# Rebalancing of the projection phase, buffer placement for V and x quarters, and finer stepping of the group norms

A Trainium2 kernel in Tile, reviewed for correctness before it was run.

## The reference

~~~python
import math
import jax, jax.numpy as jnp
from jax import lax
import numpy as np
D_MODEL = 1024
BATCH = 1
SEQ = 1024
DEPTH = 1
DEC_BATCH = 8
DEC_SEQ = 16
PAST_LEN = 1024
CHUNK = 64
N_PAST_CHUNKS = 8
BAND = (N_PAST_CHUNKS + 1) * CHUNK
HEAD_DIM = 64
ATT_W = D_MODEL // 2
N_HEADS = ATT_W // HEAD_DIM
CONV_CH = D_MODEL - ATT_W
N_CONV_GROUPS = CONV_CH // HEAD_DIM
MIX_W = ATT_W + CONV_CH
PROJ_W = 3 * ATT_W + 3 * CONV_CH
CONV_W = 3
REL_CLIP = 128
D_FF = ((8 * D_MODEL // 3 + 127) // 128) * 128
EPS = 1e-6
NEG_INF = -1e30
SCALE = HEAD_DIM ** -0.5
kernel_name = "hybrid_streaming_encoder_step"
def rmsnorm(x, g):
    xf = x.astype(jnp.float32)
    y = xf * lax.rsqrt(jnp.mean(xf * xf, axis=-1, keepdims=True) + EPS)
    return (y * g.astype(jnp.float32)).astype(x.dtype)
def group_rmsnorm(x, g, groups):
    shp = x.shape
    xf = x.astype(jnp.float32).reshape(shp[:-1] + (groups, shp[-1] // groups))
    y = xf * lax.rsqrt(jnp.mean(xf * xf, axis=-1, keepdims=True) + EPS)
    return (y.reshape(shp) * g.astype(jnp.float32)).astype(x.dtype)
def causal_dwconv(u_ext, w):
    T = u_ext.shape[1] - (CONV_W - 1)
    out = w[0] * u_ext[:, 0:T]
    for i in range(1, CONV_W):
        out = out + w[i] * u_ext[:, i:i + T]
    return out
def rel_bias(table, q_off, k_off):
    idx = jnp.clip(q_off[:, None] - k_off[None, :], -REL_CLIP, REL_CLIP) + REL_CLIP
    return table[:, idx]
def band_softmax(qc, kb, vb, bias, mask):
    s = jnp.einsum('bcqhd,bckhd->bchqk', qc, kb).astype(jnp.float32) + bias.astype(jnp.float32)
    s = jnp.where(mask[None, :, None, None, :], s, NEG_INF)
    p = jax.nn.softmax(s, axis=-1).astype(vb.dtype)
    return jnp.einsum('bchqk,bckhd->bcqhd', p, vb)
def chunk_band_attention(q, k, v, table):
    Bn, T, H, Dh = q.shape
    nc = T // CHUNK
    qc = (q * SCALE).reshape(Bn, nc, CHUNK, H, Dh)
    pad = jnp.zeros((Bn, N_PAST_CHUNKS, CHUNK, H, Dh), k.dtype)
    def band(t):
        tp = jnp.concatenate([pad, t.reshape(Bn, nc, CHUNK, H, Dh)], axis=1)
        return jnp.concatenate([tp[:, s:s + nc] for s in range(N_PAST_CHUNKS + 1)], axis=2)
    kb, vb = band(k), band(v)
    k_off = jnp.arange(BAND) - N_PAST_CHUNKS * CHUNK
    bias = rel_bias(table, jnp.arange(CHUNK), k_off)
    slot_ok = (jnp.arange(nc)[:, None] + jnp.arange(N_PAST_CHUNKS + 1)[None, :]) >= N_PAST_CHUNKS
    mask = jnp.repeat(slot_ok, CHUNK, axis=1)
    out = band_softmax(qc, kb, vb, bias, mask)
    return out.reshape(Bn, T, H * Dh)
def cached_band_attention(q, k, v, table, ck, cv):
    Bn, Tn, H, Dh = q.shape
    Lc = ck.shape[1]
    kb = jnp.concatenate([ck, k], axis=1)[:, None]
    vb = jnp.concatenate([cv, v], axis=1)[:, None]
    k_off = jnp.arange(Lc + Tn) - Lc
    bias = rel_bias(table, jnp.arange(Tn), k_off)
    mask = jnp.ones((1, Lc + Tn), dtype=bool)
    out = band_softmax((q * SCALE)[:, None], kb, vb, bias, mask)
    return out.reshape(Bn, Tn, H * Dh)
def trunk_layer(x, attn_fn, conv_hist, ffn_hist, ln1, w_in, rel_table, conv_w, attn_g, conv_g,
                w_out, ln2, w_up, fconv_w, fconv_b, w_down):
    Bn, T, _ = x.shape
    h = rmsnorm(x, ln1)
    proj = h @ w_in
    q = proj[..., 0:ATT_W].reshape(Bn, T, N_HEADS, HEAD_DIM)
    k = proj[..., ATT_W:2 * ATT_W].reshape(Bn, T, N_HEADS, HEAD_DIM)
    v = proj[..., 2 * ATT_W:3 * ATT_W].reshape(Bn, T, N_HEADS, HEAD_DIM)
    o = 3 * ATT_W
    bg = proj[..., o:o + CONV_CH]
    cg = proj[..., o + CONV_CH:o + 2 * CONV_CH]
    hv = proj[..., o + 2 * CONV_CH:o + 3 * CONV_CH]
    att = attn_fn(q, k, v, rel_table)
    u_ext = jnp.concatenate([conv_hist, cg * hv], axis=1)
    z = bg * causal_dwconv(u_ext, conv_w)
    mixed = jnp.concatenate([group_rmsnorm(att, attn_g, N_HEADS),
                             group_rmsnorm(z, conv_g, N_CONV_GROUPS)], axis=-1) @ w_out
    x = x + mixed
    up = rmsnorm(x, ln2) @ w_up
    up_ext = jnp.concatenate([ffn_hist, up], axis=1)
    a = causal_dwconv(up_ext, fconv_w) + fconv_b
    x = x + (jax.nn.silu(a[..., :D_FF]) * a[..., D_FF:]) @ w_down
    return x, k, v, u_ext[:, -(CONV_W - 1):], up_ext[:, -(CONV_W - 1):]
def setup_inputs(seed: int = 0) -> dict:
    key = jax.random.key(seed)
    ks = jax.random.split(key, 24)
    f32 = jnp.float32
    att_cache = min(N_PAST_CHUNKS * CHUNK, PAST_LEN)
    n = lambda i, shape, s: jax.random.normal(ks[i], shape, f32) * s
    return {
        "x_prompt": n(0, (BATCH, SEQ, D_MODEL), 1.0),
        "x_sample": n(1, (DEC_BATCH, DEC_SEQ, D_MODEL), 1.0),
        "cache_attn_k": n(2, (DEPTH, DEC_BATCH, att_cache, N_HEADS, HEAD_DIM), 1.0),
        "cache_attn_v": n(3, (DEPTH, DEC_BATCH, att_cache, N_HEADS, HEAD_DIM), 1.0),
        "state_mix_conv": n(4, (DEPTH, DEC_BATCH, CONV_W - 1, CONV_CH), 1.0),
        "state_ffn_conv": n(5, (DEPTH, DEC_BATCH, CONV_W - 1, 2 * D_FF), 1.0),
        "ln1": 1.0 + n(6, (DEPTH, D_MODEL), 0.02),
        "w_in": n(7, (DEPTH, D_MODEL, PROJ_W), D_MODEL ** -0.5),
        "rel_table": n(8, (DEPTH, N_HEADS, 2 * REL_CLIP + 1), 0.2),
        "conv_w": n(9, (DEPTH, CONV_W, CONV_CH), CONV_W ** -0.5),
        "attn_g": 1.0 + n(10, (DEPTH, ATT_W), 0.02),
        "conv_g": 1.0 + n(11, (DEPTH, CONV_CH), 0.02),
        "w_out": n(12, (DEPTH, MIX_W, D_MODEL), MIX_W ** -0.5),
        "ln2": 1.0 + n(13, (DEPTH, D_MODEL), 0.02),
        "w_up": n(14, (DEPTH, D_MODEL, 2 * D_FF), D_MODEL ** -0.5),
        "fconv_w": n(15, (DEPTH, CONV_W, 2 * D_FF), CONV_W ** -0.5),
        "fconv_b": n(16, (DEPTH, 2 * D_FF), 0.01),
        "w_down": n(17, (DEPTH, D_FF, D_MODEL), D_FF ** -0.5),
        "final_norm": 1.0 + n(18, (D_MODEL,), 0.02),
    }
def reference(x_prompt, x_sample, cache_attn_k, cache_attn_v, state_mix_conv, state_ffn_conv,
              ln1, w_in, rel_table, conv_w, attn_g, conv_g, w_out, ln2, w_up, fconv_w, fconv_b,
              w_down, final_norm):
    Bp, Tp, _ = x_prompt.shape
    keep = min(N_PAST_CHUNKS * CHUNK, Tp)
    xp, xs = x_prompt, x_sample
    kp_l, vp_l, cp_l, fp_l = [], [], [], []
    ks_l, vs_l, cs_l, fs_l = [], [], [], []
    for l in range(DEPTH):
        w = (ln1[l], w_in[l], rel_table[l], conv_w[l], attn_g[l], conv_g[l], w_out[l],
             ln2[l], w_up[l], fconv_w[l], fconv_b[l], w_down[l])
        zc = jnp.zeros((Bp, CONV_W - 1, CONV_CH), xp.dtype)
        zf = jnp.zeros((Bp, CONV_W - 1, 2 * D_FF), xp.dtype)
        xp, kp, vp, cp, fp = trunk_layer(xp, chunk_band_attention, zc, zf, *w)
        kp_l.append(kp[:, Tp - keep:])
        vp_l.append(vp[:, Tp - keep:])
        cp_l.append(cp)
        fp_l.append(fp)
        ck, cv = cache_attn_k[l], cache_attn_v[l]
        samp_attn = lambda q, k, v, t, ck=ck, cv=cv: cached_band_attention(q, k, v, t, ck, cv)
        xs, kk, vv, cs, fs = trunk_layer(xs, samp_attn, state_mix_conv[l], state_ffn_conv[l], *w)
        ks_l.append(kk)
        vs_l.append(vv)
        cs_l.append(cs)
        fs_l.append(fs)
    y_prompt = rmsnorm(xp, final_norm)
    y_sample = rmsnorm(xs, final_norm)
    return (y_prompt, y_sample,
            jnp.stack(kp_l), jnp.stack(vp_l), jnp.stack(cp_l), jnp.stack(fp_l),
            jnp.stack(ks_l), jnp.stack(vs_l), jnp.stack(cs_l), jnp.stack(fs_l))
_first_inputs = setup_inputs
def setup_inputs(seed=0):
    import zlib
    import numpy as np
    out = dict(_first_inputs(seed))
    spreads = {}
    factors = {'attn_g': 4.968, 'conv_g': 5.15, 'ln2': 2.724, 'fconv_b': 8.0, 'final_norm': 2.885}
    for name, (base, spread) in spreads.items():
        noise = np.random.default_rng([zlib.crc32(name.encode()), seed]).standard_normal(out[name].shape)
        drawn = base * np.exp(spread * noise) if base else spread * noise
        out[name] = __import__('jax').numpy.asarray(drawn.astype(out[name].dtype))
    for name, factor in factors.items():
        out[name] = (out[name] * factor).astype(out[name].dtype)
    return out
_narrow_inputs = setup_inputs
def setup_inputs(seed=0):
    out = dict(_narrow_inputs(seed))
    wider = {'attn_g': 3.6, 'conv_g': 3.6, 'ln2': 3.03, 'final_norm': 3.25}
    for name, times in wider.items():
        mean = out[name].mean()
        out[name] = (mean + times * (out[name] - mean)).astype(out[name].dtype)
    return out
_drawn_inputs = setup_inputs
def setup_inputs(seed=0):
    import zlib
    import numpy as np
    out = dict(_drawn_inputs(seed))
    spreads = {}
    factors = {}
    for name, (base, spread) in spreads.items():
        noise = np.random.default_rng([zlib.crc32(name.encode()), seed]).standard_normal(out[name].shape)
        drawn = base * np.exp(spread * noise) if base else spread * noise
        out[name] = __import__('jax').numpy.asarray(drawn.astype(out[name].dtype))
    for name, factor in factors.items():
        out[name] = (out[name] * factor).astype(out[name].dtype)
    return out
~~~

## The kernel before

This version passed the check below.

Parts that the change does not touch are left out, as marked.

~~~python
from collections import deque
from contextlib import ExitStack
import numpy as np
import concourse.bass as bass
import concourse.tile as tile
from concourse import mybir
from concourse._compat import with_exitstack
F32 = mybir.dt.float32
R32 = mybir.dt.float32r
AF = mybir.ActivationFunctionType
ALU = mybir.AluOpType
P = 128
D = 1024
KT = 8
NB = 3
GT = 288
BT = 384
TOK = 1152
SEQ = 1024
NS = 8
TS = 16
NF = 22
PAIRS = 4
PAST = 512
NK = PAST + TS
EXT = 2 + SEQ + NS * (TS + 2)
CV = EXT - 2
EPS = 1e-6
NEG = -1e30
HT = TOK // 2
CH = HT // 2
NT = TOK // P
NCONV = 2
EARLY = 6 * P - HT
C_ID, C_ONE, C_IND, C_SM, C_SC, C_END = 0, 128, 129, 193, 197, 198
# ... lines 36 to 40 left out
def body(ctx: ExitStack, tc: tile.TileContext, A: dict):
    nc = tc.nc
    PSUM = bass.MemoryType.PSUM
    act, vec, pool, pe, sync = nc.scalar, nc.vector, nc.gpsimd, nc.tensor, nc.sync
    cp = ctx.enter_context(tc.tile_pool(name="cp", bufs=1))
    dp = ctx.enter_context(tc.tile_pool(name="dp", bufs=1, space=bass.MemoryType.DRAM))
    qkd = [dp.tile([P, TOK], F32, name=f"qkd{n}", tag=f"qkd{n}") for n in range(2)]
    vd = dp.tile([P, 9 * 256], F32, name="vd", tag="vd")
    zd = [dp.tile([P, TOK], F32, name=f"zd{j}", tag=f"zd{j}") for j in range(4)]
    early = ctx.enter_context(ExitStack())
    wp = early.enter_context(tc.tile_pool(name="wp", bufs=2))
    hp = early.enter_context(tc.tile_pool(name="hp", bufs=5))
    x2d = [dp.tile([P, D], F32, name=f"x2d{t}", tag=f"x2d{t}") for t in range(NT)]
    xnd = [dp.tile([P, 4, TOK], F32, name=f"xnd{n}", tag=f"xnd{n}") for n in range(2)]
    md = [dp.tile([P, TOK], F32, name=f"md{f}", tag=f"md{f}") for f in range(NF)]
    cst = cp.tile([P, C_END], F32, name="cst")
    vecs = cp.tile([P, 16], F32, name="vecs")
    cw = cp.tile([P, 4, 3], F32, name="cw")
    chist = cp.tile([P, 4, NS, 2], F32, name="chist")
    cpst = cp.tile([P, 4, 2], F32, name="cpst")
    RT = cp.tile([P, 9], F32, name="RT")
    ident = cst[:, C_ID : C_ID + P]
    selc = cst[:, C_SC : C_SC + 1]
    allone = cp.tile([P, 32], F32, name="allone")
# ... lines 65 to 68 left out
    def quad(name):
        return pq.tile([P, 1024], F32, tag="q", name=name)
    def bank(name):
        return pa.tile([P, 512], F32, tag="a", name=name)
    def raw_w(src):
        wr = wp.tile([P, 1024], F32, tag="wr", name="wr")
        sync.dma_start(wr, src)
        return wr
    def load_w(src, then=None, wr=None):
        loaded = wr is not None
        wr = wr if loaded else wp.tile([P, 1024], F32, tag="wr", name="wr")
        wh = wp.tile([P, 1024], R32, tag="wh", name="wh")
        wl = wp.tile([P, 1024], R32, tag="wl", name="wl")
# ... lines 82 to 89 left out
    def mm3(ps, lh, ll, rh, rl, start, stop):
        pe.matmul(ps, lh, rh, start=start, stop=False)
        pe.matmul(ps, lh, rl, start=False, stop=False)
        pe.matmul(ps, ll, rh, start=False, stop=stop)
    def wide_mm3(ps, lh, ll, wh, wl, start, stop):
        for l, w, x, y in ((lh, wh, start, False), (lh, wl, False, False), (ll, wh, False, stop)):
            for n in range(2):
# ... lines 97 to 105 left out
    def rsqrt(tp, ve, out=None, npart=P, tag="h", width=BT, bufs=3):
        r = tp.tile([P, width], F32, tag=tag, name="rsr", bufs=bufs)[:npart, : ve.shape[1]]
        t = tp.tile([P, width], F32, tag=tag, name="rst", bufs=bufs)[:npart, : ve.shape[1]]
# ... lines 109 to 115 left out
    def rstd_of(tp, rows, weight, rt, bank):
# ... lines 117 to 120 left out
        ve = tp.tile([P, 9], F32, tag="rv", name="ve", bufs=3)[:, :n]
# ... lines 122 to 125 left out
        for lo in range(0, n, per):
            ps = bank("rb")
            for t in range(lo, lo + per):
                d = tp.tile([P, P], F32, tag="s", name="rd", bufs=4)
                vec.tensor_scalar(d, ident, 0.0, rt[:, t : t + 1], ALU.mult, ALU.add)
                pe.matmul(ps[:, (t - lo) * P : (t - lo + 1) * P], d, ident, start=True, stop=True)
            yield lo // per, ps[:, : per * P]
    def block_rstd(tp, part, sq, rt, bank):
        st = bank("st")
# ... lines 135 to 138 left out
        act.activation(part, st[:, :n], AF.Copy)
        yield
        rows = [part[:, t * P : (t + 1) * P] for t in range(n // P)]
        for got in rstd_of(tp, rows, selc, rt, bank):
            yield got and got[1]
    XH = [hp.tile([P, 4, TOK], R32, tag="H", name=f"XH{i}") for i in range(2)]
    XL = [hp.tile([P, 4, TOK], R32, tag="H", name=f"XL{i}") for i in range(2)]
# ... lines 146 to 149 left out
    def t_sums(raws, c, src, gain=None):
        for k in range(4):
            raw = raws()
            for r, (i, j) in zip(raw, ((0, 0), (0, 1), (1, 0), (1, 1))):
                sync.dma_start(r, src(i, k, slice(j * HT + c.start, j * HT + c.stop)))
            b11, b12, b21, b22 = raw
            if gain is None:
                vec.tensor_tensor(b11, b12, b11, ALU.subtract)
                vec.tensor_tensor(b12, b22, b12, ALU.subtract)
                vec.tensor_tensor(b22, b22, b11, ALU.subtract)
                vec.tensor_tensor(b21, b21, b22, ALU.subtract)
            else:
                g0, g1 = gain[:, k : k + 1], gain[:, 4 + k : 5 + k]
                act.activation(b11, b11, AF.Copy, scale=g0)
                act.activation(b12, b12, AF.Copy, scale=g0)
                vec.tensor_tensor(b11, b12, b11, ALU.subtract)
                vec.scalar_tensor_tensor(b12, b22, g1, b12, ALU.mult, ALU.subtract)
                vec.scalar_tensor_tensor(b22, b22, g1, b11, ALU.mult, ALU.subtract)
                vec.scalar_tensor_tensor(b21, b21, g1, b22, ALU.mult, ALU.subtract)
            for T, r in ((T1, b11), (T3, b12), (T2, b22), (T4, b21)):
                act.activation(T[:, k, c], r, AF.Copy)
                vec.tensor_tensor(T[:, 4 + k, c], r, T[:, k, c].bitcast(F32), ALU.subtract)
            yield
    def halves(t):
        return t.rearrange("p (a c) -> p a c", a=2)
    def evict(dst, ps, hf, plus=None):
        if hf == 0:
            parts = [(halves(dst[:, 2 : 2 + HT]), halves(ps)[:, :, :CH], plus and halves(plus))]
        else:
            smp = dst[:, 2 + SEQ :].rearrange("p (s w) -> p s w", w=TS + 2)[:, :, 2 : TS + 2]
            n = SEQ - HT - CH
            parts = [(dst[:, 2 + HT : 2 + HT + CH], ps[:, :CH], plus and plus[:, :CH])]
            parts.append((dst[:, 2 + HT + CH : 2 + SEQ], ps[:, 512 : 512 + n], plus and plus[:, CH : CH + n]))
            parts.append((smp, like(ps[:, 512 + n : 512 + CH], smp), plus and like(plus[:, CH + n :], smp)))
        for d, p, s in parts:
            if s is None:
                act.activation(d, p, AF.Copy)
            else:
                vec.tensor_tensor(d, p, s, ALU.add)
    def SH(i):
        return HH[0][:, i, HT : HT + 512]
    def SL(i):
        return HL[0][:, i, HT : HT + 512]
    class Pair:
        def __init__(self, f, srcs, w2=None, h1=None):
            self.f = f
            self.w1 = wp.tile([P, 1024], F32, tag="wr", name="w1")
            self.w2 = wp.tile([P, 1024], F32, tag="wh", name="w2") if w2 is None else w2
            self.h1 = h1
            sync.dma_start(self.w1, srcs[0])
            sync.dma_start(self.w2, srcs[1])
            self.a11, self.a12 = self.w1[:, :512], self.w1[:, 512:]
            self.a21, self.a22 = self.w2[:, :512], self.w2[:, 512:]
        def split1(self):
            if self.h1 is None:
                self.h1 = wp.tile([P, 1024], R32, tag="wl", name="h1")
            act.activation(self.h1, self.w1, AF.Copy)
            vec.tensor_tensor(l1, self.w1, self.h1.bitcast(F32), ALU.subtract)
        def sums(self):
            self.r1, self.r2 = (p3.tile([P, HT], F32, tag=t, name=t)[:, :512] for t in ("r1", "r2"))
            vec.tensor_tensor(self.r1, self.a21, self.a22, ALU.add)
            vec.tensor_tensor(self.r2, self.r1, self.a11, ALU.subtract)
        def split_s(self, i):
            raw = self.r2 if i % 2 else self.r1
            if i == 2:
                vec.tensor_tensor(raw, self.a11, self.a21, ALU.subtract)
            if i == 3:
                vec.tensor_tensor(raw, self.a12, raw, ALU.subtract)
            act.activation(SH(i), raw, AF.Copy)
            vec.tensor_tensor(SL(i), raw, SH(i).bitcast(F32), ALU.subtract)
        def split22(self):
            w = wp.tile([P, 1024], R32, tag="wl", name="w22")
            self.h22, self.l22 = w[:, :512], w[:, 512:]
            act.activation(self.h22, self.a22, AF.Copy)
            vec.tensor_tensor(self.l22, self.a22, self.h22.bitcast(F32), ALU.subtract)
    def product(ps, ah, al, bh, bl, start):
        for n in range(2):
            for k in range(4):
# ... lines 228 to 230 left out
                for m, (l, r) in enumerate(((ah, bh), (ah, bl), (al, bh))):
                    pe.matmul(
                        dst,
                        l[:, c],
                        r[:, k, bs],
                        start=start and k == 0 and m == 0,
                        stop=k == 3 and m == 2,
                        skip_group_check=True,
                    )
    def quarter(i, j):
        return HH[i][:, :, j * HT : (j + 1) * HT], HL[i][:, :, j * HT : (j + 1) * HT]
    def hi_lo(T):
        return T[:, :4], T[:, 4:]
    def snap(ps, tag):
        s = p3.tile([P, HT], F32, tag=tag, name="snap")
# ... lines 246 to 248 left out
    def fast_pair(p, nxt, kind):
        new, evict, ready, gate, spare = kind
        a, ext = quad("A"), {}
        product(a, p.h1[:, :512], l1[:, :512], *quarter(0, 0), True)
        after, gate_prev = tail
        after()
        s1 = snap(a, "sa")
        bb = quad("B")
        product(bb, p.h1[:, 512:], l1[:, 512:], *quarter(1, 0), True)
        gate_prev()
        eg = new(p.f, 0)
        evict(eg, bb, 0, s1)
        if nxt:
            nxt.split1()
        product(a, SH(1), SL(1), *hi_lo(T2), False)
        s2 = snap(a, "sb")
        if nxt:
            nxt.sums()
            nxt.split_s(1)
        else:
            spare(0)
        c = quad("C")
        product(c, SH(0), SL(0), *hi_lo(T1), True)
        s5 = snap(c, "sa")
        if nxt:
            nxt.split_s(0)
        else:
            spare(1)
        product(a, SH(2), SL(2), *hi_lo(T3), False)
        ev = new(p.f, 1)
        evict(ev, a, 1, s5)
        if nxt:
            nxt.split_s(2)
        product(c, SH(3), SL(3), *quarter(1, 1), False)
        evict(eg, c, 1, s2)
        if nxt:
            nxt.split_s(3)
        else:
            spare(2)
        ga = ready(p.f, 0, eg)
        if not nxt:
            spare(3)
        product(a, p.h22, p.l22, *hi_lo(T4), False)
        if nxt:
            nxt.split22()
        va = []
        def after():
            evict(ev, a, 0)
            va.append(ready(p.f, 1, ev))
        tail[:] = after, lambda: gate(p.f, ga, va[0])
    with ExitStack() as s2:
        RB = s2.enter_context(tc.tile_pool(name="rb", bufs=1)).tile([P, TOK], F32, name="RB")
        s1 = s2.enter_context(ExitStack())
        p3 = s1.enter_context(tc.tile_pool(name="p1", bufs=1, reuse_waits="tile"))
        spst = s1.enter_context(ExitStack())
        pa = spst.enter_context(tc.tile_pool(name="pa0", bufs=4, space=PSUM, reuse_waits="tile"))
        pst = spst.enter_context(tc.tile_pool(name="pst0", bufs=1, space=PSUM, reuse_waits="tile"))
        def big(dt=F32, name="t"):
            return p2.tile([P, EXT], dt, tag="t", name=name, bufs=4)
        def small(name, dt=F32):
            return p2.tile([P, BT], dt, tag="h", name=name, bufs=3)
        def scrap(name):
            return p2.tile([P, P], F32, tag="s", name=name, bufs=4)
        def half(name):
            return p2.tile([P, 9 * 256], F32, tag="V2", name=name, bufs=2)
        def x_tiles(tag):
            t = p3.tile([P, 8, HT], F32, tag=tag, name="xr").rearrange("p a b -> p (a b)")
# ... lines 316 to 320 left out
        def split_x(b, xr):
            bs = slice(b * BT, (b + 1) * BT)
            for k in range(KT):
                v = xr[k // 2][:, k % 2]
                act.activation(xh(k)[:, bs], v, AF.Copy, scale=ln1[:, k : k + 1])
                vec.scalar_tensor_tensor(
                    xl(k)[:, bs], v, ln1[:, k : k + 1], xh(k)[:, bs].bitcast(F32), ALU.mult, ALU.subtract
                )
            for q in range(4):
                act.activation(xr[q], xr[q], AF.Square)
        def rstd_x(b, xr):
            part = p3.tile([P, HT], F32, tag="sa", name="rp")[:, :BT]
            *_, ps = block_rstd(p3, part, lambda k: xr[k // 2][:, k % 2], RT[:, 3 * b : 3 * b + 3], wide)
            vec.tensor_copy(RB[:, b * BT : (b + 1) * BT], ps)
        def wide(name):
            return pst.tile([P, 1024], F32, tag="T" if name == "rs" else "S", name=name)
        def group_norm(srcs, gains):
            st = bank("pg")
            for n, src in enumerate(srcs):
                for b in range(4):
                    sq = small("gsq")[:, :GT]
                    act.activation(sq, src[:, b * GT : (b + 1) * GT], AF.Square)
                    pe.matmul(st[32 * b : 32 * b + 32, :GT], ind[n], sq, start=n == 0, stop=n == 1)
                    yield
            ve = small("gve")[:, :GT]
            vec.tensor_scalar(ve, st[:, :GT], EPS, None, ALU.add)
            y = rsqrt(p2, ve)
            yh, yl = small("yh", R32)[:, :GT], small("yl", R32)[:, :GT]
            act.activation(yh, y, AF.Copy)
            vec.tensor_tensor(yl, y, yh.bitcast(F32), ALU.subtract)
            yield
            for n, (src, gain) in enumerate(zip(srcs, gains)):
                for b in range(4):
                    ex = bank("pe")[:, :GT]
                    rs = slice(32 * b, 32 * b + 32)
                    pe.matmul(ex, selr[rs, n], yh[rs], start=True, stop=False)
                    pe.matmul(ex, selr[rs, n], yl[rs], start=False, stop=True)
                    v = src[:, b * GT : (b + 1) * GT]
                    vec.scalar_tensor_tensor(v, v, gain, ex, ALU.mult, ALU.mult)
                    yield
        def take(steps, n):
            for _ in range(n):
                next(steps, None)
        late = {}
        def norm_of(kind, n):
            if kind == "a":
                srcs, gains = [AR[:, 2 * n + m] for m in range(2)], again
            else:
                srcs, gains = [z_of(2 * n + m) for m in range(2)], cgain
            return group_norm(srcs, [gains[:, 2 * n + m : 2 * n + m + 1] for m in range(2)])
        VH = {}
        def v_tile(out, w, tt):
            ps = bank("pv")[:, :256]
            for k in range(KT):
                wh, wl = w[k // 4]
                ks = slice((k % 4) * 256, (k % 4 + 1) * 256)
                xs = slice(tt * P, (tt + 1) * P)
                pe.matmul(ps, xh(k)[:, xs], wh[:, ks], start=k == 0, stop=False)
                pe.matmul(ps, xl(k)[:, xs], wh[:, ks], start=False, stop=False)
                pe.matmul(ps, xh(k)[:, xs], wl[:, ks], start=False, stop=k == KT - 1)
            act.activation(out, ps, AF.Copy, scale=RT[:, tt : tt + 1])
        def v_done(hf):
            v = VH[hf].rearrange("p (t c) -> p t c", t=9)
            pool.dma_start(A["vout"][:, :, hf * 256 : (hf + 1) * 256], v[:, 4:9])
            pool.tensor_copy(VS[:, hf * 256 : (hf + 1) * 256], v[:, 8])
        def v_rest(w):
            VH[1] = half("VH1")
            for tt in range(9):
                v_tile(VH[1][:, tt * 256 : (tt + 1) * 256], w, tt)
                if tt == 8:
                    v_done(1)
                yield
        QK = {}
        def q_block(w, QF, b, ps=None):
            ps = unit(w, xh, xl, b) if ps is None else ps
            bs = slice(b * BT, (b + 1) * BT)
            vec.scalar_tensor_tensor(QF[:, bs], ps, 0.125, RB[:, bs], ALU.mult, ALU.mult)
        def k_block(w, KF, b, ps=None):
            ps = unit(w, xh, xl, b) if ps is None else ps
            bs = slice(b * BT, (b + 1) * BT)
            vec.tensor_tensor(KF[:, bs], ps, RB[:, bs], ALU.mult)
        def qk_done(g, QF, KF):
            pool.dma_start(A["kout"][g], KF[:, 512:TOK])
# ... lines 404 to 406 left out
        def project_qk(g):
            wq = load_w(A["win"][g])
            QF = big(name="QF")
            for b in range(NB):
# ... lines 411 to 413 left out
            KF = big(name="KF")
# ... lines 415 to 419 left out
        def stacks(QF, KF, hd):
            own = slice(64 * hd, 64 * hd + 64)
            oth = slice(64 - 64 * hd, 128 - 64 * hd)
            QS, KH, KL = (p2a.tile([P, SEQ], R32, tag="k4", name=n, bufs=6) for n in ("QS", "KH", "KL"))
# ... lines 424 to 430 left out
        def load_bias(h):
            bt = p2a.tile([P, 640], F32, tag="P", name="bt", bufs=6)
# ... lines 433 to 436 left out
        def softmax(S, bias, n, halves, SC):
            nl = p2.tile([P, 2], F32, tag="nl", name="nl", bufs=3)
# ... lines 439 to 452 left out
        def prompt_front(i, st, bt):
            QS, KH, KL = st
            kt0 = max(0, i - 4)
            n = (i - kt0 + 1) * P
            S = pst.tile([P, 1024], F32, tag="S", name="S")
# ... lines 458 to 463 left out
            SC = p2a.tile([P, 640], F32, tag="P", name="SC", bufs=6)
# ... lines 465 to 467 left out
        def prompt_back(SC, n):
            T = pst.tile([P, 1024], F32, tag="T", name="T")
# ... lines 470 to 472 left out
        def prompt_pv(h, i, pt):
            O = bank("po")
# ... lines 475 to 488 left out
        def load_kv(g, j):
            kv = hp.tile([P, 4, TOK], F32, tag="H", name="KV").rearrange("p a b -> p (a b)")
# ... lines 491 to 499 left out
        def load_sb(g):
            SB = wp.tile([P, 1024], F32, tag="wh", name="SB")
# ... lines 502 to 506 left out
        def load_qb(g, j):
            qb = wp.tile([P, 1024], F32, tag="wl", name="QB")[:, :P].rearrange("p (s c) -> p s c", s=4)
# ... lines 509 to 516 left out
        def sample_front(g, j, SB, KC, qb):
            np_ = scrap("NP").rearrange("p (s t) -> p s t", s=NS)
            pool.memset(np_, 0.0)
            S = pst.tile([P, 1024], F32, tag="S", name="S")
# ... lines 521 to 529 left out
            SC = wp.tile([P, 1024], F32, tag="wr", name="SS")[:, :640]
# ... lines 531 to 534 left out
        def sample_t(SC, np_):
            T = pst.tile([P, 1024], F32, tag="T", name="T")
# ... lines 537 to 540 left out
        def sample_pv(g, j, PT, l, VC):
            O = bank("pso")
# ... lines 543 to 566 left out
        def mix_tile(n):
            return p3.tile([P, EXT], F32, tag="ev" if n else "eg", name="mx")
# ... lines 569 to 574 left out
        def cu_ready(j, n, ext):
# ... lines 576 to 585 left out
            cv = CVT[j] = p3.tile([P, EXT], F32, tag="cv" if j % 2 else "cg", name="cv")
# ... lines 587 to 606 left out
        def defer(n, f):
            later.append([n, f])
        def fill(n):
            while n > 0 and fillers:
                try:
                    next(fillers[0])
                except StopIteration:
                    fillers.popleft()
# ... lines 615 to 621 left out
        def drain():
            while fillers:
                fill(1)
        pool.dma_start(vecs, A["vecs"])
        pool.dma_start(cst, A["cst"])
        xr = x_tiles("T4")
        wq = load_w(A["win"][0], then=lambda: load_x(0, xr, [0]))
        load_x(0, xr, [1, 2, 3])
        wk = load_w(A["win"][4])
        split_x(0, xr)
        QF, KF = mix_tile(0), mix_tile(1)
        for b in range(NB):
            uq = unit(wq, xh, xl, b)
            uk = unit(wk, xh, xl, b)
            nxt = load_x(b + 1, x_tiles("T3" if b == 0 else "T4")) if b + 1 < NB else None
            rstd_x(b, xr)
            if nxt is not None:
                split_x(b + 1, nxt)
            q_block(wq, QF, b, uq)
            k_block(wk, KF, b, uk)
            xr = nxt
        for t, d in zip((QF, KF), qkd):
            pool.dma_start(d, t[:, :TOK])
        pool.dma_start(cw, A["cw"])
        pool.dma_start(chist, A["chist"])
        HH, HL = XH, XL
        T1 = hp.tile([P, 8, HT], R32, tag="H", name="T1")
        T2, T3, T4 = (p3.tile([P, 8, HT], R32, tag=f"T{n}", name=f"T{n}") for n in (2, 3, 4))
        l1 = p3.tile([P, 1024], R32, name="l1")
        def x_quarters():
            return [p3.tile([P, HT], F32, tag=t, name="raw") for t in ("sa", "sb", "r1", "r2")]
        making = t_sums(x_quarters, slice(0, HT), lambda i, k, c: A["xf"][:, 4 * i + k, c], ln1)
        w = [load_w(A["wv"][0, q]) for q in range(2)]
        todo = [("c", 0), ("c", 1), ("b", 0), ("c", 2), ("c", 3), ("b", 2)]
        def in_pair(n, **where):
            kind, j = todo[n]
            cols = (12 + j, 16 + j) if kind == "c" else (8 + j, 9 + j)
            return Pair(j, [A["win"][c] for c in cols], **where)
        for lo, n, tag in ((0, 4, "cg"), (4, 4, "cv"), (8, 1, "cg")):
            vt = p3.tile([P, EXT], F32, tag=tag, name="vt")
            for tt in range(lo, lo + n):
                v_tile(vt[:, (tt - lo) * 256 : (tt - lo + 1) * 256], w, tt)
                if tt % 2 == 0 and tt < 8:
                    next(making)
                if tt == 2:
                    f32 = mix_tile(1)[:, :1024]
                    hi = p3.tile([P, EXT], R32, tag="eg", name="h1")[:, :1024]
                    p = in_pair(0, w2=f32, h1=hi)
                if tt == 7:
                    p.split1()
            pool.dma_start(vd[:, lo * 256 : (lo + n) * 256], vt[:, : n * 256])
        next(making, None)
        spst.close()
        p.sums()
        for n in (1, 0, 2, 3):
            p.split_s(n)
        p.split22()
        pq = s1.enter_context(tc.tile_pool(name="pq0", bufs=4, space=PSUM, reuse_waits="tile"))
        again_x, wv = [], []
        def rest(n):
            if n == 0:
                t = p3.tile([P, 8, HT], F32, tag="T2", name="xr").rearrange("p a b -> p (a b)")
                again_x.append(t[:, :2048].rearrange("p (k c) -> p k c", k=4))
                sync.dma_start(again_x[0], A["xf"][:, :4, HT : HT + 512])
                wv.extend(raw_w(A["wv"][1, q]) for q in range(2))
            elif n == 2:
                for k in range(4):
                    v, hi, lo = again_x[0][:, k], SH(k), SL(k)
                    act.activation(hi, v, AF.Copy, scale=ln1[:, k : k + 1])
                    vec.scalar_tensor_tensor(lo, v, ln1[:, k : k + 1], hi.bitcast(F32), ALU.mult, ALU.subtract)
            elif n == 3:
                wv[:] = [load_w(None, wr=r) for r in wv]
        c_kind = cu_new, evict, cu_ready, no_gate, None
        b_kind = lambda j, n: mix_tile(n), b_evict, b_ready, no_gate, rest
        tail[:] = lambda: None, lambda: None
        for n in range(len(todo)):
            nxt = in_pair(n + 1) if n + 1 < len(todo) else None
            fast_pair(p, nxt, c_kind if todo[n][0] == "c" else b_kind)
            p = nxt
        tail[0]()
        tail[1]()
        s1.close()
        p2a = s2.enter_context(tc.tile_pool(name="p2a", bufs=1, reuse_waits="tile"))
        p2 = s2.enter_context(tc.tile_pool(name="p2", bufs=1, reuse_waits="tile"))
        spst = ctx.enter_context(ExitStack())
        pa = spst.enter_context(tc.tile_pool(name="pa", bufs=4, space=PSUM, reuse_waits="tile"))
        pst = spst.enter_context(tc.tile_pool(name="pst", bufs=1, space=PSUM, reuse_waits="tile"))
        AR = hp.tile([P, 4, TOK], F32, tag="H", name="AR")
        QF, KF = big(name="QF"), big(name="KF")
# ... lines 711 to 714 left out
        selr = p2.tile([P, 2, P], R32, name="selr")
        NKt = p2.tile([P, PAIRS, P], F32, name="NKt")
        VS = p2.tile([P, 512], F32, name="VS")
        sel = small("sel")[:, : 2 * P].rearrange("p (n c) -> p n c", n=2)
        pool.dma_start(sel, A["sel"])
        Z = {}
# ... lines 721 to 730 left out
        def closing():
            order = [(g, j) for g in range(PAIRS) for j in range(2)]
            SB = {0: load_sb(0)}
            KV = {n: load_kv(*order[n]) for n in range(4)}
            QB = {0: load_qb(*order[0])}
            load_z(1)
            norms = [norm_of("z", 0), norm_of("z", 1)]
            def some(n):
                while norms and n > 0:
                    try:
                        next(norms[0])
                        n -= 1
                    except StopIteration:
                        norms.pop(0)
            def front(n):
                g, j = order[n]
                fr[n] = sample_front(g, j, SB[g], KV[n][0], QB[n])
            fr, om = {}, {}
            front(0)
            SB[1], QB[1] = load_sb(1), load_qb(*order[1])
            some(4)
            yield
            for n, (g, j) in enumerate(order):
                SC, l, np_ = fr[n]
                sample_t(SC, np_)
                if n + 1 < len(order):
                    front(n + 1)
                some(4)
                yield
                om[n] = sample_pv(g, j, SC, l, KV[n][1])
                if n:
                    sample_out(*order[n - 1], om.pop(n - 1))
                if n + 4 < len(order):
                    KV[n + 4] = load_kv(*order[n + 4])
                if n + 2 < len(order):
                    QB[n + 2] = load_qb(*order[n + 2])
                    if (n + 2) % 2 == 0 and n + 2 > 2:
                        SB[order[n + 2][0]] = load_sb(order[n + 2][0])
                if n == 4:
                    norms.append(norm_of("a", 0))
                if n in (5, 6):
                    operand(1)
                    for k in ((4, 5), (6, 7))[n - 5]:
                        split_m(k)
                some(4)
                yield
            sample_out(*order[7], om.pop(7))
            while norms:
                some(1)
            yield
        MH, ML = {}, {}
        def operand(n):
            if n not in MH:
                MH[n], ML[n] = (hp.tile([P, 4, TOK], R32, tag="H", name=m) for m in ("MH", "ML"))
# ... lines 785 to 788 left out
        def split_m(k, parts=1):
            src = AR[:, k] if k < 4 else Z[k - 4]
            for p in range(parts):
                ps = slice(p * TOK // parts, (p + 1) * TOK // parts)
                act.activation(mh(k)[:, ps], src[:, ps], AF.Copy)
                vec.tensor_tensor(ml(k)[:, ps], src[:, ps], mh(k)[:, ps].bitcast(F32), ALU.subtract)
        plan = [(v_rest(wv), 9, 5), (project_qk(1), 6, 14), (project_qk(2), 6, 30), (project_qk(3), 6, 46), (closing(), 18, 64)]
        fillers.extend(f for f, _, _ in plan)
        due, at, t0 = [0.0], 0, 0
        for _, n, t in plan:
            due += [at + n * (x + 1) / (t - t0) for x in range(t - t0)]
            at, t0 = at + n, t
        due += [float(at)] * 64
        fill(2)
        qk_done(0, QF, KF)
        v_done(0)
        st, bt = {}, {}
        for h in range(2):
            st[h] = stacks(*QK[0], h)
            bt[h] = load_bias(h)
            fill(1)
        done = 4
        vec.tensor_copy(selr, sel)
        flow = [(h, i) for h in range(8) for i in range(8)]
        pair, prev = [], None
        def finish(prev):
            h, i, p = prev
            prompt_back(p[0], p[2])
            pair.append(p)
        for t, (h, i) in enumerate(flow):
            if t == 36:
                load_z(0)
            if i == 6 and 1 <= h < 7:
                st[h + 1] = stacks(*QK[(h + 1) // 2], (h + 1) % 2)
                bt[h + 1] = load_bias(h + 1)
            cur = (h, i, prompt_front(i, st[h], bt[h]))
            n = max(0, int(due[t + 1]) - done)
            fill(n)
            done += n
            if len(pair) == 2:
                prompt_pv(pair_at[0], pair_at[1], pair)
                pair.clear()
            if prev is not None:
                finish(prev)
                pair_at = (prev[0], prev[1] - 1)
            prev = cur
        if len(pair) == 2:
            prompt_pv(pair_at[0], pair_at[1], pair)
            pair.clear()
        finish(prev)
        fill(1)
        prompt_pv(7, 6, pair)
        drain()
        late["a"] = norm_of("a", 1)
        def wide2(name):
            t = wide(name)
            return [t[:, :512], t[:, 512:]]
        ks = (4, 5, 6, 7, 0, 1, 2, 3)
        wo = {k: load_w(A["wout"][k]) for k in ks[:2]}
        acc = {0: wide2("rs"), 1: wide2("rb"), 2: [bank("po2"), bank("po2")]}
        def out_rows(n, k, ts, acc):
            wh, wl = wo[k]
            for t in ts:
                rows = slice(t * P, (t + 1) * P)
                wide_mm3(acc[t], mh(k)[:, rows], ml(k)[:, rows], wh, wl, n == 0, n == KT - 1)
        step = 0
        for n, k in enumerate(ks):
            if n + 1 < KT and ks[n + 1] not in wo:
                wo[ks[n + 1]] = load_w(A["wout"][ks[n + 1]])
            for t in (2, 0, 1):
                out_rows(n, k, (t,), acc)
                if 3 <= step < 9:
                    take(late["a"], 3)
                step += 1
                if step in (1, 2):
                    operand(0)
                    split_m(step - 1)
                elif step == 10:
                    for m in (2, 3):
                        split_m(m, 3)
        pool.dma_start(A["cpout"], cpst)
        pool.dma_start(A["csout"], chist)
    def tok_norm(tp, x, ss, t):
        sq = tp.tile([P, D], F32, tag="xn", name="sq", bufs=2)
        act.activation(sq, x, AF.Square, scale=D**-0.5, accum_out=ss[:, t : t + 1])
    def tok_rstd(tp, ss, lo, hi):
        ve = tp.tile([P, 9], F32, tag="rv", name="ve", bufs=6)[:, : hi - lo]
        vec.tensor_scalar(ve, ss[:, lo:hi], EPS, None, ALU.add)
        rsqrt(tp, ve, RT[:, lo:hi], tag="rv", width=9, bufs=6)
    HH, HL = [[M[n] for n in range(2)] for M in (MH, ML)]
    first = {}
    s3 = ctx.enter_context(ExitStack())
    pt = s3.enter_context(tc.tile_pool(name="pt", bufs=1, reuse_waits="tile"))
    T1 = hp.tile([P, 8, HT], R32, tag="H", name="T1")
    T2, T3, T4 = (pt.tile([P, 8, HT], R32, tag=f"T{n}", name=f"T{n}") for n in (2, 3, 4))
    def normed(i, k, c):
        return xnd[i][:, k, c]
    with ExitStack() as so:
        po = so.enter_context(tc.tile_pool(name="po", bufs=1, reuse_waits="tile"))
        lnb = po.tile([P, D], F32, name="lnb")
        ss = po.tile([P, NT], F32, name="ss")
        sync.dma_start(lnb, A["gains"][0])
        X2 = {}
        def load_xt(t):
            X2[t] = po.tile([P, D], F32, tag="x2", name="x2", bufs=3)
# ... lines 894 to 901 left out
        def turn(t):
            xn = po.tile([P, D], F32, tag="xn", name="xn", bufs=2)
            vec.scalar_tensor_tensor(xn, X2.pop(t), RT[:, t : t + 1], lnb, ALU.mult, ALU.mult)
            T = quad("T")
# ... lines 906 to 908 left out
            for n in range(2):
                src = T[:, 512 * n : 512 * n + 512].rearrange("p (c t) -> p c t", c=4)
                hi, lo = HH[n][:, :, cols], HL[n][:, :, cols]
                raw = po.tile([P, 4, P], F32, tag="raw", name="raw", bufs=3)
# ... lines 913 to 923 left out
        pq = ctx.enter_context(tc.tile_pool(name="pq", bufs=4, space=PSUM, reuse_waits="tile"))
        def strips():
            return [po.tile([P, EARLY], F32, name="strip", tag=f"strip{n}", bufs=2) for n in range(4)]
# ... lines 927 to 973 left out
    p3 = s3.enter_context(tc.tile_pool(name="p3", bufs=1, reuse_waits="tile"))
    l1 = p3.tile([P, 1024], R32, name="l1")
    fhist = p3.tile([P, 2 * NF, NS, 2], F32, name="fhist")
    fpst = p3.tile([P, 2 * NF, 2], F32, name="fpst")
    fw = p3.tile([P, 2 * NF, 4], F32, name="fw")
    sync.dma_start(fhist, A["fhist"])
    sync.dma_start(fw, A["fw"])
    def new_ext(n):
        ext = p3.tile([P, EXT], F32, tag="eg" if n < NF else "ev", name="ext")
# ... lines 983 to 986 left out
    def conv(n, ext):
# ... lines 988 to 990 left out
        cv = p3.tile([P, EXT], F32, tag="cg" if n < NF else "cv", name="cv")
# ... lines 992 to 997 left out
    def gate(f, ga, va):
# ... lines 999 to 1002 left out
        ms = p3.tile([P, P], F32, tag="ms", name="ms")
# ... lines 1004 to 1015 left out
    class Early:
        def __init__(self, gs, pool_, tag, raw_tag, sample_tag):
            e = pool_.tile([P, 8, HT], R32, tag=tag, name="E").rearrange("p a b -> p (a b)")
            smp = p3.tile([P, HT], F32, tag=sample_tag, name="es")
            self.steps = []
            for n, g in enumerate(gs):
                f, o = NF // 2 + g, n * 2304
                raw = wp.tile([P, 1024], F32, tag=raw_tag, name="er")
# ... lines 1024 to 1043 left out
    def quarters():
        return [p3.tile([P, HT], F32, tag=t, name="raw")[:, EARLY:] for t in ("sa", "sb", "r1", "r2")]
# ... lines 1046 to 1084 left out
    p4 = ctx.enter_context(tc.tile_pool(name="p4", bufs=1, reuse_waits="tile"))
    HF = NF // 2
    X, Y = ([quad(n) for _ in range(2)] for n in "XY")
    X, Y = ([q[n // 2][:, 512 * (n % 2) : 512 * (n % 2) + 512] for n in range(4)] for q in (X, Y))
    def flat(name="f"):
        return p4.tile([P, 512], F32, tag="f", name=name, bufs=80)
# ... lines 1091 to 1094 left out
    def parts(raw):
        return split([p4.tile([P, 512], R32, tag="w", name="w", bufs=16) for _ in range(2)], raw)
    def load_s(f):
        t = p4.tile([P, P], F32, tag="sr", name="sr", bufs=6)
        sync.dma_start(t, md[f][:, SEQ:])
        return t
    def parts_s(raw):
        t = p4.tile([P, 2 * P], R32, tag="sw", name="sw", bufs=4)
# ... lines 1103 to 1112 left out
    KEPT, YT = {}, {}
# ... lines 1114 to 1272 left out
    fnb = p4.tile([P, D], F32, name="fnb")
    ss4 = p4.tile([P, NT, 2], F32, name="ss4")
# ... lines 1275 to 1282 left out
    def square(t, n):
        v = half_of(t, n)
        sq = p4.tile([P, 512], F32, tag="sq", name="sq")
# ... lines 1286 to 1288 left out
    def finish(t):
        k = tile_of(t)
        ve = p4.tile([P, 9], F32, tag="rv", name="ve", bufs=9)[:, :1]
# ... lines 1292 to 1321 left out
def kernel(**inputs):
# ... lines 1323 to 1385 left out
    A = {}
    for k, v in ins.items():
        A[k] = nc.dram_tensor("in_" + k, v.shape, mybir.dt.from_np(v.dtype), kind="ExternalInput").ap()
    for k, s in outs.items():
        A[k] = nc.dram_tensor("out_" + k, s, F32, kind="ExternalOutput").ap()
# ... lines 1391 to 1413 left out
~~~

## The change

The change shortens stalls in the projection and attention phases. Half of the low-part subtractions for the x quarter sums move to GpSimd. The quarter staging alternates between two buffer sets, and the V tiles move to the `wr` weight slots so that `cv` and `eg` are free for that staging. The last pair keeps its `h22`/`l22` split in `r1`/`r2`, which frees a `wl` slot so the second V weights can be split earlier. The group-norm root is cut into smaller generator steps, the first z norm moves into the attention loop, and the filler schedule is retuned to match.

~~~diff
--- before.py
+++ after.py
@@ -167,9 +167,10 @@
                 vec.scalar_tensor_tensor(b22, b22, g1, b11, ALU.mult, ALU.subtract)
                 vec.scalar_tensor_tensor(b21, b21, g1, b22, ALU.mult, ALU.subtract)
             for T, r in ((T1, b11), (T3, b12), (T2, b22), (T4, b21)):
                 act.activation(T[:, k, c], r, AF.Copy)
-                vec.tensor_tensor(T[:, 4 + k, c], r, T[:, k, c].bitcast(F32), ALU.subtract)
+                lo = pool if gain is not None and T in (T3, T4) else vec
+                lo.tensor_tensor(T[:, 4 + k, c], r, T[:, k, c].bitcast(F32), ALU.subtract)
             yield
     def halves(t):
         return t.rearrange("p (a c) -> p a c", a=2)
     def evict(dst, ps, hf, plus=None):
@@ -190,13 +191,13 @@
         return HH[0][:, i, HT : HT + 512]
     def SL(i):
         return HL[0][:, i, HT : HT + 512]
     class Pair:
-        def __init__(self, f, srcs, w2=None, h1=None):
+        def __init__(self, f, srcs, w2=None, h1=None, last=False):
             self.f = f
             self.w1 = wp.tile([P, 1024], F32, tag="wr", name="w1")
             self.w2 = wp.tile([P, 1024], F32, tag="wh", name="w2") if w2 is None else w2
-            self.h1 = h1
+            self.h1, self.last = h1, last
             sync.dma_start(self.w1, srcs[0])
             sync.dma_start(self.w2, srcs[1])
             self.a11, self.a12 = self.w1[:, :512], self.w1[:, 512:]
             self.a21, self.a22 = self.w2[:, :512], self.w2[:, 512:]
@@ -216,11 +217,14 @@
             if i == 3:
                 vec.tensor_tensor(raw, self.a12, raw, ALU.subtract)
             act.activation(SH(i), raw, AF.Copy)
             vec.tensor_tensor(SL(i), raw, SH(i).bitcast(F32), ALU.subtract)
-        def split22(self):
-            w = wp.tile([P, 1024], R32, tag="wl", name="w22")
-            self.h22, self.l22 = w[:, :512], w[:, 512:]
+        def split22(self, last=False):
+            if last:
+                self.h22, self.l22 = (p3.tile([P, HT], R32, tag=t, name=t)[:, :512] for t in ("r1", "r2"))
+            else:
+                w = wp.tile([P, 1024], R32, tag="wl", name="w22")
+                self.h22, self.l22 = w[:, :512], w[:, 512:]
             act.activation(self.h22, self.a22, AF.Copy)
             vec.tensor_tensor(self.l22, self.a22, self.h22.bitcast(F32), ALU.subtract)
     def product(ps, ah, al, bh, bl, start):
         for n in range(2):
@@ -289,9 +293,9 @@
         if not nxt:
             spare(3)
         product(a, p.h22, p.l22, *hi_lo(T4), False)
         if nxt:
-            nxt.split22()
+            nxt.split22(nxt.last)
         va = []
         def after():
             evict(ev, a, 0)
             va.append(ready(p.f, 1, ev))
@@ -343,9 +347,11 @@
                     pe.matmul(st[32 * b : 32 * b + 32, :GT], ind[n], sq, start=n == 0, stop=n == 1)
                     yield
             ve = small("gve")[:, :GT]
             vec.tensor_scalar(ve, st[:, :GT], EPS, None, ALU.add)
-            y = rsqrt(p2, ve)
+            got = []
+            yield from root_steps(ve, got)
+            y = got[0]
             yh, yl = small("yh", R32)[:, :GT], small("yl", R32)[:, :GT]
             act.activation(yh, y, AF.Copy)
             vec.tensor_tensor(yl, y, yh.bitcast(F32), ALU.subtract)
             yield
@@ -361,8 +367,18 @@
         def take(steps, n):
             for _ in range(n):
                 next(steps, None)
         late = {}
+        def root_steps(ve, y):
+            r, t = small("rsr")[:, :GT], small("rst")[:, :GT]
+            act.activation(r, ve, AF.Sqrt)
+            yield
+            vec.reciprocal(r, r)
+            vec.tensor_tensor(t, r, r, ALU.mult)
+            yield
+            vec.scalar_tensor_tensor(t, t, -0.5, ve, ALU.mult, ALU.mult)
+            vec.scalar_tensor_tensor(r, t, 1.5, r, ALU.add, ALU.mult)
+            y.append(r)
         def norm_of(kind, n):
             if kind == "a":
                 srcs, gains = [AR[:, 2 * n + m] for m in range(2)], again
             else:
@@ -647,26 +663,32 @@
         HH, HL = XH, XL
         T1 = hp.tile([P, 8, HT], R32, tag="H", name="T1")
         T2, T3, T4 = (p3.tile([P, 8, HT], R32, tag=f"T{n}", name=f"T{n}") for n in (2, 3, 4))
         l1 = p3.tile([P, 1024], R32, name="l1")
+        sets = []
         def x_quarters():
-            return [p3.tile([P, HT], F32, tag=t, name="raw") for t in ("sa", "sb", "r1", "r2")]
+            sets.append(0)
+            if len(sets) % 2:
+                return [p3.tile([P, HT], F32, tag=t, name="raw") for t in ("sa", "sb", "r1", "r2")]
+            ts = [p3.tile([P, EXT], F32, tag=tag, name="raw") for tag in ("cv", "eg")]
+            return [t[:, c : c + HT] for t in ts for c in (0, HT)]
         making = t_sums(x_quarters, slice(0, HT), lambda i, k, c: A["xf"][:, 4 * i + k, c], ln1)
         w = [load_w(A["wv"][0, q]) for q in range(2)]
         todo = [("c", 0), ("c", 1), ("b", 0), ("c", 2), ("c", 3), ("b", 2)]
         def in_pair(n, **where):
             kind, j = todo[n]
             cols = (12 + j, 16 + j) if kind == "c" else (8 + j, 9 + j)
             return Pair(j, [A["win"][c] for c in cols], **where)
-        for lo, n, tag in ((0, 4, "cg"), (4, 4, "cv"), (8, 1, "cg")):
-            vt = p3.tile([P, EXT], F32, tag=tag, name="vt")
+        next(making)
+        for lo, n in ((0, 4), (4, 4), (8, 1)):
+            vt = wp.tile([P, 1024], F32, tag="wr", name="vt")
             for tt in range(lo, lo + n):
                 v_tile(vt[:, (tt - lo) * 256 : (tt - lo + 1) * 256], w, tt)
-                if tt % 2 == 0 and tt < 8:
+                if tt in (1, 3, 5):
                     next(making)
                 if tt == 2:
                     f32 = mix_tile(1)[:, :1024]
-                    hi = p3.tile([P, EXT], R32, tag="eg", name="h1")[:, :1024]
+                    hi = p3.tile([P, EXT], R32, tag="cg", name="h1")[:, :1024]
                     p = in_pair(0, w2=f32, h1=hi)
                 if tt == 7:
                     p.split1()
             pool.dma_start(vd[:, lo * 256 : (lo + n) * 256], vt[:, : n * 256])
@@ -684,19 +706,19 @@
                 again_x.append(t[:, :2048].rearrange("p (k c) -> p k c", k=4))
                 sync.dma_start(again_x[0], A["xf"][:, :4, HT : HT + 512])
                 wv.extend(raw_w(A["wv"][1, q]) for q in range(2))
             elif n == 2:
+                wv[:] = [load_w(None, wr=r) for r in wv]
+            elif n == 3:
                 for k in range(4):
                     v, hi, lo = again_x[0][:, k], SH(k), SL(k)
                     act.activation(hi, v, AF.Copy, scale=ln1[:, k : k + 1])
                     vec.scalar_tensor_tensor(lo, v, ln1[:, k : k + 1], hi.bitcast(F32), ALU.mult, ALU.subtract)
-            elif n == 3:
-                wv[:] = [load_w(None, wr=r) for r in wv]
         c_kind = cu_new, evict, cu_ready, no_gate, None
         b_kind = lambda j, n: mix_tile(n), b_evict, b_ready, no_gate, rest
         tail[:] = lambda: None, lambda: None
         for n in range(len(todo)):
-            nxt = in_pair(n + 1) if n + 1 < len(todo) else None
+            nxt = in_pair(n + 1, last=n + 2 == len(todo)) if n + 1 < len(todo) else None
             fast_pair(p, nxt, c_kind if todo[n][0] == "c" else b_kind)
             p = nxt
         tail[0]()
         tail[1]()
@@ -733,9 +755,9 @@
             SB = {0: load_sb(0)}
             KV = {n: load_kv(*order[n]) for n in range(4)}
             QB = {0: load_qb(*order[0])}
             load_z(1)
-            norms = [norm_of("z", 0), norm_of("z", 1)]
+            norms = [norm_of("z", 1)]
             def some(n):
                 while norms and n > 0:
                     try:
                         next(norms[0])
@@ -747,16 +769,16 @@
                 fr[n] = sample_front(g, j, SB[g], KV[n][0], QB[n])
             fr, om = {}, {}
             front(0)
             SB[1], QB[1] = load_sb(1), load_qb(*order[1])
-            some(4)
+            some(3)
             yield
             for n, (g, j) in enumerate(order):
                 SC, l, np_ = fr[n]
                 sample_t(SC, np_)
                 if n + 1 < len(order):
                     front(n + 1)
-                some(4)
+                some(3)
                 yield
                 om[n] = sample_pv(g, j, SC, l, KV[n][1])
                 if n:
                     sample_out(*order[n - 1], om.pop(n - 1))
@@ -771,9 +793,9 @@
                 if n in (5, 6):
                     operand(1)
                     for k in ((4, 5), (6, 7))[n - 5]:
                         split_m(k)
-                some(4)
+                some(3)
                 yield
             sample_out(*order[7], om.pop(7))
             while norms:
                 some(1)
@@ -798,27 +820,30 @@
         for _, n, t in plan:
             due += [at + n * (x + 1) / (t - t0) for x in range(t - t0)]
             at, t0 = at + n, t
         due += [float(at)] * 64
-        fill(2)
+        fill(3)
         qk_done(0, QF, KF)
         v_done(0)
         st, bt = {}, {}
         for h in range(2):
             st[h] = stacks(*QK[0], h)
             bt[h] = load_bias(h)
-            fill(1)
-        done = 4
+            fill(2)
+        done = 7
         vec.tensor_copy(selr, sel)
         flow = [(h, i) for h in range(8) for i in range(8)]
         pair, prev = [], None
         def finish(prev):
             h, i, p = prev
             prompt_back(p[0], p[2])
             pair.append(p)
         for t, (h, i) in enumerate(flow):
-            if t == 36:
+            if t == 34:
                 load_z(0)
+                late["z"] = norm_of("z", 0)
+            if 36 <= t < 47:
+                take(late["z"], 2)
             if i == 6 and 1 <= h < 7:
                 st[h + 1] = stacks(*QK[(h + 1) // 2], (h + 1) % 2)
                 bt[h + 1] = load_bias(h + 1)
             cur = (h, i, prompt_front(i, st[h], bt[h]))
~~~

## The check

The check is the build for the chip, then a run in the instruction-level simulator with its race detector on. The run must end, and the outputs must be finite and agree with the reference within bounds. The ways it can end:

A. it passes
B. a data race: two accesses to the same memory (SBUF, PSUM or DRAM) that nothing orders, a PSUM bank conflict among them
C. a semaphore race: a wait that different increments can meet, or an increment or clear that is not ordered with a wait and can change what the wait sees
D. deadlock or hang: instructions wait on each other for ever, whether the build finds the cycle, the simulator stops, or the run times out
E. NaN or inf turns up in an output or on the way
F. wrong values: finite, but they differ from the reference by more than the check allows
G. a read of memory that was never written or still holds another tile's data, or an access out of bounds
H. the build refuses the kernel: no space, an operand or instruction that the hardware rules do not allow, or a check of the builder such as low-precision accumulation
I. the chip stops the program with an error

## The review, before the run

**Group-norm stepping (highest risk).** `group_norm` is a generator, and its callers advance it by fixed counts. What matters is how many `next` calls cover all its work.

- Before: 8 calls for the squares, 1 for `ve`, rsqrt, `yh` and `yl`, and 8 for the scaling. That is 17 calls.
- After: `yield from root_steps(ve, got)` adds two yields. Calls 1–8 do the squares, 9 ends at the Sqrt, 10 at `r*r`, and 11 at `yl`. Calls 12–19 do the scaling, so 19 calls are needed.

There are four consumers:

- `late["z"]`: `36 <= t < 47` with `take(..., 2)` gives 22 calls. This is enough. It ends by t = 45, before `closing()` starts at t = 46, so two norms never compete for the three `h` slots.
- `norm_of("z", 1)` in `closing`: `some(3)` allows up to 42 steps before the split of k = 6, 7 at n == 6. This is enough.
- `norm_of("a", 0)`: it is joined at n == 4 and finished by `while norms: some(1)`. This is enough.
- `late["a"] = norm_of("a", 1)`: it is driven only by `if 3 <= step < 9: take(late["a"], 3)`. Steps 3 to 8 give 6 × 3 = 18 calls, one short of 19. No visible later line advances it.

The step that never runs is n = 1, b = 3, the `vec.scalar_tensor_tensor(v, v, gain, ex, ...)` on `AR[:, 3]`, columns 864 to 1151. At step 10, `split_m(3, 3)` splits those columns raw. Heads 6 and 7 then enter `w_out` without rstd or gain for prompt tokens 864–1023 and for every sample token.

The gains are near 5 and raw attention averages are small, so 128 of 1024 mix channels are almost lost on those rows. That is roughly a third of the mixed signal's rms. `y_prompt`, `y_sample` and the FFN states all follow from it. The data is written and finite, and Tile orders every access, so nothing else would flag it.

**Root arithmetic.** `t = -0.5*r*r*ve` and `r = (t+1.5)*r` is the Newton step for rsqrt. `ve`, `r` and `t` fill the three `h` slots. The next step frees `ve` and `t` without allocating first, so `yh` and `yl` fit.

**V tiles in `wr` (2 slots).** The order is raw0, raw1, vt0, w1(0), vt1, vt2, w1(1). vt1 needs vt0's store to `vd`. vt2 needs vt1's store or w1(0)'s last read in `split_s(3)`. `split_s` waits for the matmuls of `v_tile` 8, not for its eviction, so there is no cycle. The width of 1024 is exactly four V tiles.

**x quarters.** `cv` and `eg` are 1170 wide and 2 × 576 = 1152 fits. `making` is advanced at the start and at tt 1, 3 and 5, which covers all four k. `h1` in `cg` is last read by product B of the first pair, before `cu_ready` can take `cg`.

**`split22(last)`.** `r1` and `r2` are free after `split_s(3)`, and the last pair has no successor to call `sums()`. `h22` and `l22` are read before `s1.close()`. The `wl` tiles for `wv` reuse the slots of the fifth pair's `w22` and the last pair's `h1`. Both are released before the last product.

**`rest(2)` and `rest(3)` swapped.** SH(3) is read before either one, and the final product reads only `h22`, `l22` and T4. The restore of `XH[0]` still precedes the later projections.

**GpSimd subtraction.** All operands are in SBUF, start at partition 0 and are 4 bytes wide. The float32r output is the only small doubt at build.

**Filler counts.** 3 + 2 + 2 = 7 matches `done = 7`. A negative difference is clamped by `max(0, ...)`.

**`load_z(0)` at t = 34.** The last `prompt_pv` of head 3 is traced at t = 33, so the move is consistent even if it reuses the first V half.

The place that deserves the least trust is the fixed drive of `late["a"]` in the output-projection loop.

A 3%, B 1%, C 1%, D 2%, E 1%, F 88%, G 1%, H 3%, I 0%.

Forecast: F

## The result

The version gave wrong values.

~~~text
output 0 (1, 1024, 1024): relative error 1.653e-01 (under 2e-2 is asked for); farthest at (0, 872, 772): 4.295979022979736 for -1.8154617547988892
output 1 (8, 16, 1024): relative error 4.108e-01 (under 2e-2 is asked for); farthest at (6, 6, 19): -0.8586134910583496 for 5.072123050689697
output 2 (1, 1, 512, 8, 64): relative error 4.393e-07 (under 2e-2 is asked for); farthest at (0, 0, 71, 1, 49): 2.022523880004883 for 2.022520065307617
output 3 (1, 1, 512, 8, 64): relative error 4.398e-07 (under 2e-2 is asked for); farthest at (0, 0, 474, 7, 54): -3.1584906578063965 for -3.1584863662719727
output 4 (1, 1, 2, 512): relative error 8.463e-07 (under 2e-2 is asked for); farthest at (0, 0, 1, 54): 0.9222277402877808 for 0.9222237467765808
output 5 (1, 1, 2, 5632): relative error 3.488e-01 (under 2e-2 is asked for); farthest at (0, 0, 0, 3197): -2.068725347518921 for 1.4838850498199463
output 6 (1, 8, 16, 8, 64): relative error 4.396e-07 (under 2e-2 is asked for); farthest at (0, 1, 8, 0, 38): 1.0270111560821533 for 1.0270079374313354
output 7 (1, 8, 16, 8, 64): relative error 4.381e-07 (under 2e-2 is asked for); farthest at (0, 5, 5, 6, 46): 3.365013360977173 for 3.365016460418701
output 8 (1, 8, 2, 512): relative error 8.231e-07 (under 2e-2 is asked for); farthest at (0, 7, 0, 377): 5.511868476867676 for 5.511862277984619
output 9 (1, 8, 2, 5632): relative error 3.348e-01 (under 2e-2 is asked for); farthest at (0, 4, 1, 5138): 2.6382455825805664 for -1.6143163442611694
~~~

## Why

**The fault.** The change adds two steps to `group_norm`, and one of its callers still drives it with a fixed number of calls that is now one too few.

Before the change the generator needed 17 `next` calls: 8 for the squares, 1 for `ve` through `yl`, and 8 for the scaling. `yield from root_steps(ve, got)` adds two bare `yield`s, so the count after the change is:

- calls 1–8: squares, two sources by four blocks;
- call 9: up to the Sqrt; call 10: `vec.reciprocal` and `r*r`; call 11: through `yl`;
- calls 12–19: scaling, `n` = 0 then 1, `b` = 0 to 3 each.

The attention norm of the second half, `late["a"] = norm_of("a", 1)`, is advanced only by `if 3 <= step < 9:` with `take(late["a"], 3)`. Steps 3 to 8 make 6 × 3 = 18 calls. That was one more than needed before, and is one fewer than needed now. `take` returns silently when its count is used up, so nothing complains.

The missing call 19 is `n` = 1, `b` = 3. It holds the `selr` matmuls and `vec.scalar_tensor_tensor(v, v, gain, ex, ALU.mult, ALU.mult)` for `AR[:, 3]`, columns 3 × 288 = 864 to 1151. When `step` reaches 10, `split_m(m, 3)` for m = 3 splits those columns without rstd or gain. They enter the output projection raw. They are heads 6 and 7 for prompt tokens 864–1023 and for all 128 sample tokens.

**How the message fits.**

- Outputs 2, 3, 4, 6, 7 and 8 (K, V and the mix-conv states) do not pass through the group norm and agree to better than 1e-6.
- Outputs 0, 1, 5 and 9 lie downstream of `w_out` and are all wrong. The farthest prompt element is at token 872, inside 864–1023.
- Output 5 covers the last two prompt tokens and output 9 the last two sample tokens of each stream, all inside the strip. Their errors are close: 3.488e-01 and 3.348e-01. The lost share is 128 of 1024 mix channels, and sqrt(128/1024) ≈ 0.35.
- By this account every row of output 1, printed at 0.411, is wrong, and 160 of the 1024 rows of output 0. If the measure is a ratio of norms, which is not stated, then 0.411 × sqrt(160/1024) ≈ 0.162, against 0.165 printed.

**Repair.** No repair is shown. The smallest is to give the norm enough calls before the split, for example `if 3 <= step < 10:`, which makes 7 × 3 = 21 calls. The `take` at step 9 runs before `step += 1` brings it to 10 and `split_m(3, 3)` is emitted, so the missing strip would be scaled in time. Running `late["a"]` to exhaustion just before that split does the same and does not depend on a count. Either would cure the cause, because the missing instructions would be emitted. Not run.

**What has nothing to do with it.** The other three drives of `group_norm` are long enough. `late["z"]` gets 22 calls. For `norm_of("z", 1)`, `some(3)` allows up to 42 steps before `split_m` of k = 6 and 7, and 30 of them come before `norm_of("a", 0)` is put behind it. `norm_of("a", 0)` is finished by `while norms:`. The K, V and conv-state outputs give no sign of harm from moving the V tiles to `wr`, and the run ended with no race or unwritten read reported.

**Not settled.** No per-row errors are printed, so rows 0–863 of `y_prompt` are cleared only by the arithmetic above. No run isolates the missing step.

## On a chip

Yes: the missing matmuls and multiply are never emitted when the kernel is traced, so a chip would run the same incomplete program and give wrong, finite outputs without an error. This rests on the code, since no chip run is shown.

## The review in hindsight

The review named the cause and chose the right letter. The deciding step was to recount the `next` calls of `group_norm` after `yield from root_steps(ve, got)` and to hold that number against each caller: "Steps 3 to 8 give 6 × 3 = 18 calls, one short of 19."

It then worked out which step is lost, `n` = 1 and `b` = 3, and turned that into columns 864 to 1151 of `AR[:, 3]`. The run bears out the predicted region: the farthest prompt error is at token 872, the sample output is wrong, and the outputs taken before `w_out` are clean. Its estimate of "roughly a third of the mixed signal's rms" is close to the 0.33 to 0.35 printed for the FFN states.

It also cleared the other three consumers, two by count and one by its `while norms:` loop, instead of assuming that they had been retuned. The two `take` sites look alike, and only one has enough calls.

## What to carry to other kernels

When a change adds or removes a `yield` in a generator that emits instructions, recount the `next` calls it needs and compare that number with every caller that advances it a fixed number of times, including callers the change does not touch. A helper such as `take`, which makes a fixed number of `next(steps, None)` calls, does not tell a finished generator from an unfinished one, and lost in-place steps can show up as nothing more than wrong values in the strip they would have processed and in what is computed from it. Finish such a generator explicitly before the first reader of its result. To locate the loss, see which outputs are still exact and where the farthest element lies.
